# A change to a kernel

A Trainium2 kernel in Tile. Each change is traced through the code before it is run; then its result is given, and at the end why.

## The inputs

From the reference program:

~~~python
D_MODEL = 1024
BATCH = 1
SEQ = 512
DEPTH = 2
S5_WIDTH = D_MODEL // 2
S5_GROUP = 16
S5_GROUPS = S5_WIDTH // S5_GROUP
S5_STATE = 64
DT_MIN = 1e-3
DT_MAX = 1e-1
SB_WIDTH = D_MODEL - S5_WIDTH
SB_HEAD_DIM = 64
SB_HEADS = SB_WIDTH // SB_HEAD_DIM
SB_BLOCK = 128
EVEN_IN = S5_WIDTH + 3 * SB_WIDTH
CONV_WIDTH = D_MODEL
CONV_SIZE = 31
FFN_HIDDEN = 4 * D_MODEL
N_EVEN = (DEPTH + 1) // 2
N_ODD = DEPTH // 2
DEEPNORM_ALPHA = (2 * DEPTH) ** 0.25
DEEPNORM_BETA = (8 * DEPTH) ** -0.25
LN_EPS = 1e-5
kernel_name = "s5_stickbreak_conformer_deepnorm_hybrid"
~~~

The reference program's inputs, by name, type and shape:

~~~text
x: float32 [1, 512, 1024]
ln1_g: float32 [2, 1024]
ln1_b: float32 [2, 1024]
ln2_g: float32 [2, 1024]
ln2_b: float32 [2, 1024]
ffn_w1: float32 [2, 1024, 4096]
ffn_b1: float32 [2, 4096]
ffn_w2: float32 [2, 4096, 1024]
ffn_b2: float32 [2, 1024]
mix_w_in: float32 [1, 1024, 2048]
mix_b_in: float32 [1, 2048]
s5_lambda_re: float32 [1, 32, 64]
s5_lambda_im: float32 [1, 32, 64]
s5_log_dt: float32 [1, 32]
s5_b_re: float32 [1, 32, 64, 16]
s5_b_im: float32 [1, 32, 64, 16]
s5_c_re: float32 [1, 32, 16, 64]
s5_c_im: float32 [1, 32, 16, 64]
s5_d: float32 [1, 512]
s5_w_glu: float32 [1, 512, 1024]
s5_b_glu: float32 [1, 1024]
mix_w_out: float32 [1, 1024, 1024]
mix_b_out: float32 [1, 1024]
conv_w_pw1: float32 [1, 1024, 2048]
conv_b_pw1: float32 [1, 2048]
conv_w_dw: float32 [1, 31, 1024]
conv_b_dw: float32 [1, 1024]
conv_ln_g: float32 [1, 1024]
conv_ln_b: float32 [1, 1024]
conv_w_pw2: float32 [1, 1024, 1024]
conv_b_pw2: float32 [1, 1024]
~~~

## The kernel

This version passes the check below. Parts that the changes do not touch are left out, as marked.

~~~python
import math
from contextlib import ExitStack
import concourse.bass as bass
import concourse.tile as tile
from concourse import mybir
from concourse.masks import make_identity
from concourse._compat import with_exitstack
F32 = mybir.dt.float32
F32R = mybir.dt.float32r
I32 = mybir.dt.int32
AF = mybir.ActivationFunctionType
ALU = mybir.AluOpType
PSUM = bass.MemoryType.PSUM
P = 128
T = 512
H = 256
D = 1024
KT = D // P
ALPHA = 4.0 ** 0.25
EPS = 1e-5
MAGIC = 12582912.0
MASKED = -1e9
LOG2E = 1.4426950408889634
LN2HI = 0.693359375
LN2LO = -2.12194440e-4
INV2PI = 0.15915494309189535
C1 = 6.28125
C2 = 0.0019350051879882812
C3 = 3.0199159819e-07
TWOPI = 6.2831850
# ... lines 31 to 39 stand in the diff
NB = 6
NSLOT = 4
LEAD = 6
TOGETHER = {'fl1': 2}
LN_ON_V = "abcd"
ONE_SUM = "bd"
KEEP_FROM = 8
AHEAD = (5, 4)
FJ = 3
BEFORE = (1, 3, 1, 2)
MIX_BUFS = (3, 4, 1, 3, 3)
WARM = 24
QK_BUFS = (2, 2, 1, 1)
SP_BUFS = {"A": 1, "B": 2, "C": 2}
TABLES_FIRST = (0, 1, 2, 3)
ORDER = "q0 k0 v0 G0 s0 a0sB a0sC a0t q1 k1 y0 a0wB0 a0wC0 a0wC1 a0wB1 a0sA a0vC r G1 s1 a0wA0 v1 a0wA1 a0vB a1sC a1sB y1 q2 a0vA a1wC0 a1wC1 e0 G2 a1sA s2 k2 a1wB0 a0e a1t v2 a1wB1 a1vC y2 a1vB e1 a1wA0 a2sB a1wA1 q3 a1vA a1e e2 G3 a2sC s3 k3 a2wB1 a2t a2wC0 a2wC1 a2vC a2sA a2wB0 R y3 e3 v3 a3sC a2wA0 a2vB a2wA1 a3sB l0 a2vA a2e a3wC0 a3wC1 l1 a3t a3sA a3wB1 l2 l3 a3wA0 a3vC a3wB0 a3wA1 o0 o1 o2 o3 o4 o5 a3vB a3vA a3e o6 o7".split()
class Weights:
    def __init__(self, tc, ahead):
        self.tc, self.nc, self.ahead = tc, tc.nc, ahead
        self.slots, self.units, self.raw, self.urgent, self.fence, self.hold = [], [], None, True, None, False
        self.done, self.got, self.chunk, self.ready, self.kept = 0, 0, {}, {}, {}
        self.turn, self.quads, self.base = None, {}, 0
    def add_slots(self, pool, n):
        self.slots += [(pool, len(self.slots) + i) for i in range(n)]
    def fetch(self, i):
        key, src, nk, ncol, off, width = self.units[i]
        if key not in self.chunk:
            tag, bufs = (f"quad{i % 2}{i // 2 % 2}", 1) if key[0] == "f21" else ("raw", 2)
            pool = self.quad if key[0] == "f21" else self.raw
            self.chunk[key] = pool.tile([P, nk, width], F32, tag=tag, name=f"raw{i}", bufs=bufs)
            self.nc.sync.dma_start(self.chunk[key], src)
# ... lines 71 to 76 left out
    def _prep(self, n):
        nc = self.nc
        while self.done < min(n, len(self.units)):
            key, src, nk, ncol, off, width = self.units[self.done]
# ... lines 81 to 83 left out
            if key[0] == "split":
                w = tuple(pool.tile([P, nk, ncol], F32R, tag=f"w{x}{s}", name=f"w{x}{self.done}", bufs=1) for x in ("hi", "lo"))
                for x, d in zip(w, self.kept[key[1]]):
# ... lines 87 to 90 left out
            if key[0] == "quad":
                raw = self.operand(*key[1:])
            else:
                self.fetch(self.done)
                raw = self.chunk[key][:, :, off : off + ncol]
            hi = pool.tile([P, nk, ncol], F32R, tag=f"whi{s}", name=f"whi{self.done}", bufs=1)
            lo = pool.tile([P, nk, ncol], F32R, tag=f"wlo{s}", name=f"wlo{self.done}", bufs=1)
            if key[0] == "q":
                i0 = nc.scalar.mul(hi, raw, 0.125).ins
                i1 = nc.vector.scalar_tensor_tensor(lo, raw, 0.125, hi.bitcast(F32), op0=ALU.mult, op1=ALU.subtract).ins
            else:
                i0 = nc.scalar.copy(hi, raw).ins
                i1 = nc.vector.tensor_sub(lo, raw, hi.bitcast(F32)).ins
# ... lines 104 to 108 left out
    def load_quads(self, blk, w2, k0, nb):
        src = w2[k0 * P : (k0 + nb) * P].rearrange("(k e p) (f n) -> e f p k n", e=2, p=P, f=2)
        q = self.quads[blk] = {}
        for e, f in ((0, 0), (1, 0), (0, 1), (1, 1)):
            q[e, f] = self.quad.tile([P, nb // 2, T], F32, tag=f"quad{e}{f}", name=f"quad{blk}{e}{f}", bufs=1)
            self.nc.sync.dma_start(q[e, f], src[e, f])
    def operand(self, blk, i):
# ... lines 116 to 119 left out
        elif i == 6:
            sub(b11, b22, b11)
        elif i == 7:
            sub(b12, b22, b12)
        elif i == 4:
            sub(b21, b21, b11)
        return {1: b11, 2: b21, 5: b11, 6: b11, 3: b22, 7: b12, 4: b21}[i]
    def keep(self, i):
        w = self.next()
        self.kept[i] = tuple(self.tc.dram_tile([P, *w[0].shape[1:]], F32, name=f"kept{x}{i}") for x in "hl")
        for x, d in zip(w, self.kept[i]):
# ... lines 131 to 140 left out
def units_of(name, w, k0, nk, cols, width):
    ncol = 1024 // nk
    out = []
    for c in cols:
        base = c // width * width
        src = w[k0 * P : (k0 + nk) * P, base : base + width].rearrange("(k p) n -> p k n", p=P)
        out.append(((name, k0, base), src, nk, ncol, c - base, width))
# ... lines 148 to 152 left out
class Act:
    def __init__(self, tc):
        self.tc, self.nc, self.cur, self.load, self.run = tc, tc.nc, None, None, []
    def __call__(self, out, in_, func, **kw):
# ... lines 157 to 159 left out
        if want != self.cur:
            load = self.nc.scalar.preload_act_table_set(want).ins
            for name in self.run:
                self.tc.add_manual_dep(load, name, NOSYNC, reason="table set")
            self.cur, self.load, self.run = want, load, []
        ins = self.nc.scalar.activation(out, in_, func, **kw).ins
        self.tc.add_manual_dep(ins, self.load.name, NOSYNC, reason="table set")
        self.run.append(ins.name)
@with_exitstack
def kernel_body(ctx: ExitStack, tc: tile.TileContext, a: dict, out: bass.AP):
    nc = tc.nc
    act = Act(tc)
    V, S, G, PE = nc.vector, nc.scalar, nc.gpsimd, nc.tensor
# ... lines 173 to 176 left out
    def page(name, dt=F32R):
        return pgp.tile([P, T], dt, tag="pg", name=name, bufs=24)
    X = [const([P, T], f"X{j}") for j in range(KT)]
    ident = const([P, P], "ident")
    make_identity(nc, ident)
    cf = page("cf", F32)[:, :P]
# ... lines 183 to 186 left out
    V.memset(ones, 1.0 / D)
    V.memset(cf, -1.0)
    V.tensor_copy(negs, cf)
    G.affine_select(cf, cf, pattern=[[-1, P]], compare_op=ALU.is_ge, fill=0.0, base=0, channel_multiplier=1)
    V.tensor_copy(tri, cf)
    S.mul(never, ident, -MASKED)
    cb = const([P, 2], "cb")
    V.memset(cb[:, 0:1], EPS)
    V.memset(cb[:, 1:2], math.pi / 2)
    eps_c, hpi_c = cb[:, 0:1], cb[:, 1:2]
    vecs = ["s5_b_glu", "mix_b_out", "ln1_g", "ln1_b", "ln2_g", "ln2_b", "ffn_b1", "ffn_b2",
            "conv_b_pw1", "conv_b_dw", "conv_ln_g", "conv_ln_b", "conv_b_pw2"]
# ... lines 199 to 205 left out
    def pv(n, i):
        if n == "mix_b_in":
            return PB[:, i : i + 1]
        return PV[:, vrow[n] + i : vrow[n] + i + 1]
    def split(hi, lo, src):
        i0 = S.copy(hi, src).ins
        i1 = V.tensor_sub(lo, src, hi.bitcast(F32)).ins
        return i0.name, i1.name
    def gemm(ps, w, ksl, xs, c0, c1, start=True, stop=True):
        hi, lo = w
        n = len(xs)
        for k in range(n):
            xh, xl = xs[k]
            for i, (u, v) in enumerate(((hi, xh), (hi, xl), (lo, xh))):
                ins = PE.matmul(ps[:, c0:c1], u[:, k, ksl], v[:, c0:c1], start=start and k == 0 and i == 0,
# ... lines 221 to 223 left out
    wpool = wst.enter_context(tc.tile_pool(name="mw", bufs=1))
# ... lines 225 to 227 left out
    s5 = mix.enter_context(tc.tile_pool(name="s5", bufs=1))
    w_in, w_glu, w_out = a["mix_w_in"][0], a["s5_w_glu"][0], a["mix_w_out"][0]
    units = units_of("u", w_in, 0, 8, range(0, 512, 128), 128)
    for o in ORDER:
        if o[0] in "qkv":
            units += units_of(o[0], w_in, 0, 8, [512 * "-qkv".index(o[0]) + 128 * int(o[1])], 128)
        elif o in ("l0", "l2"):
            units += units_of("glu", w_glu, 0, 4, [128 * int(o[1])], 256)
            units += units_of("glu", w_glu, 0, 4, [512 + 128 * int(o[1])], 256)
        elif o in ("o0", "o2", "o4", "o6"):
            units += units_of("mo", w_out, 0, 4, [128 * int(o[1])], 256)
    units += units_of("mo", w_out, 4, 4, range(0, 2 * H, 256), 256)
# ... lines 240 to 260 left out
    W.raw, W.units = s5, units
# ... lines 262 to 291 left out
        ps = (mm if j % 2 else s5ps)(f"xT{j}")
# ... lines 293 to 325 left out
        V.tensor_scalar(o, x, s1, s2, op0=op0, op1=op1)
        return o
    def tt(o, x, y, op):
        V.tensor_tensor(o, x, y, op=op)
        return o
    def stt(o, x, s, y, op0, op1):
        V.scalar_tensor_tensor(o, x, s, y, op0=op0, op1=op1)
        return o
    def exps(x):
# ... lines 335 to 343 left out
        p2 = ki.bitcast(F32)
# ... lines 345 to 357 left out
    act(sn, th, AF.Sin, scale=0.5)
    act(ab, th, AF.Abs)
    act(cs, ab, AF.Sin, bias=hpi_c, scale=-0.5)
# ... lines 361 to 364 left out
    d2, t2 = small(), small()
# ... lines 366 to 432 left out
        V.tensor_tensor(fa, fa, fr, op=ALU.subtract)
        V.tensor_tensor(fa, fa, fb, op=ALU.add)
        ts(fr, fa, MAGIC, MAGIC, ALU.add, ALU.subtract)
        V.tensor_tensor(fa, fa, fr, op=ALU.subtract)
        tc_, ts_ = spage(f"tc{q}", "tabc", 4), spage(f"ts{q}", "tabs", 4)
        act(ts_, fa, AF.Sin, scale=TWOPI)
        act(fb, fa, AF.Abs)
        act(tc_, fb, AF.Sin, bias=hpi_c, scale=-TWOPI)
# ... lines 441 to 451 left out
    def halves(o, op, neg=False):
        def f(x, y):
            for h in range(2):
                hp = slice(h * 64, h * 64 + 64)
# ... lines 456 to 491 left out
    def s5_states(q):
# ... lines 493 to 500 left out
        m1, m2, m3, m4 = (spage(f"m{k}{q}") for k in range(4))
# ... lines 502 to 508 left out
        G.affine_select(dk, q4(r4, q).unsqueeze(2).broadcast_to([P, 4, P]), pattern=[[0, 4], [1, P]],
                        compare_op=ALU.is_gt, fill=0.0, base=0, channel_multiplier=0)
        flat = lambda x: x.rearrange("p r c -> p (r c)")
        V.tensor_tensor_scan(flat(m2), flat(dk), flat(m1), 0.0, op0=ALU.mult, op1=ALU.add)
        V.tensor_tensor_scan(flat(m4), flat(dk), flat(m3), 0.0, op0=ALU.mult, op1=ALU.add)
        n1, n2 = spage(f"n1{q}"), spage(f"n2{q}")
# ... lines 515 to 520 left out
    def s5_outputs(q):
# ... lines 522 to 527 left out
        for r in range(4):
            stt(U[:, 4 * q + r], U[:, 4 * q + r], DD[:, 4 * q + r : 4 * q + r + 1], yp[:, r * P : (r + 1) * P], ALU.mult, ALU.add)
        vv.append(U[:, 4 * q : 4 * q + 4])
    proj_last = []
    Cd = s5.tile([P, 2, 16, 16], F32, tag="Cd", name="Cd")
    def c_states(last):
        with tc.issue_after(last):
            for i in range(2):
                cp = zz(f"cp{i}")
                for b in range(4):
                    PE.transpose(cp[:, b * P : (b + 1) * P], Craw[i][:, b, :], ident)
                cv = cp.rearrange("p (r g q) -> p r g q", g=2, q=16)
                for h in range(2):
                    hp = slice(h * 64, h * 64 + 64)
                    V.tensor_copy(Cd[hp, i], cv[hp, :, h, :])
    def in_proj(tile_i, name):
        w = W.next()
        ps = mm(name)
        proj_last[:] = [gemm(ps, w, slice(0, P), xs, 0, T)]
        return ps, pv("mix_b_in", tile_i)
    Ud = [tc.dram_tile([P, T], F32, name=f"Ud{j}") for j in range(4)]
    for j in range(4):
        ps, b = in_proj(j, f"u{j}") if j else (u0, pv("mix_b_in", 0))
# ... lines 551 to 553 left out
        act(up.rearrange("p (t c) -> p c t", t=4), ps.rearrange("p (c t) -> p c t", t=4), AF.Identity, bias=b)
# ... lines 555 to 558 left out
    def rows_to_columns():
        rows = s5.tile([P, 2, P], F32, tag="sp", name="rows", bufs=6)
        G.memset(rows, 0.0)
        for n in vecs:
            src = a[n].rearrange("a (r f) -> (a r) f", f=P)
            r0, m = vrow[n], a[n].shape[0] * a[n].shape[1] // P
            done = 0
            while done < m:
                half, at = divmod(r0 + done, P)
                c = min(m - done, P - at)
                nc.sync.dma_start(rows[at : at + c, half, :], src[done : done + c])
                done += c
        rows_part.append(rows)
    rows_part = []
    def columns():
        rows, pvp = rows_part[0], mm("pvp")
        for i in range(2):
            PE.transpose(pvp[:, i * P : (i + 1) * P], rows[:, i, :], ident)
        V.tensor_copy(PV, pvp[:, :nrow])
    def projected(n, p):
        s = "qkv".index(n)
        ps, b = in_proj(4 + 4 * s + p, f"{n}{p}")
        t_ = att.tile([P, T], F32, tag=n, name=f"{n}{p}", bufs=QK_BUFS[s])
        act(t_, ps, AF.Identity, bias=b if s else bq8[:, p : p + 1])
        return t_
    cat = [None] * KT
    def attention(p):
        made = {}
        def turned(_):
            vps = mm(f"vt{p}")
            v_ = hq[f"v{p}"]
            for b in range(4):
                PE.transpose(vps[:, b * P : (b + 1) * P], v_[:, b * P : (b + 1) * P], ident)
            vt = made["vt"] = att.tile([P, 4, P], F32, tag="vt", name=f"vt{p}", bufs=QK_BUFS[3])
            S.copy(vt, vps.rearrange("p (b c) -> p b c", b=4))
        groups = {}
        for h in range(2):
            groups[f"A{h}"] = ((h, 0, 0),)
            groups[f"B{h}"] = ((h, 1, 0), (h, 3, 384))
            groups[f"C{h}"] = ((h, 2, 0),)
        at = {(h, kb): (g, o) for g, bl in groups.items() for h, kb, o in bl}
        zs, sps, ws_, summed = {}, {}, {}, [0, 0]
        def scores(c):
# ... lines 602 to 604 left out
            for pair in zip(groups[c + "0"], groups[c + "1"]):
                for h, kb, o in pair:
                    R = slice(64 * h, 64 * h + 64)
                    PE.matmul(zs[f"{c}{h}"][:, o : o + T - P * kb], k_[R, P * kb : P * kb + P], q_[R, P * kb :],
                              start=o == 0, stop=True, skip_group_check=True)
            for pair in zip(groups[c + "0"], groups[c + "1"]):
                for h, _, o in pair:
                    PE.matmul(zs[f"{c}{h}"][:, o : o + P], never, tri, start=False, stop=True, skip_group_check=True)
            for h in range(2):
                softened(f"{c}{h}")
        def softened(g):
            n = H if g[0] == "C" else T
# ... lines 617 to 619 left out
            act(sp, sp, AF.Exp, scale=-1.0)
            act(sp, sp, AF.Ln, bias=1.0)
            stt(sp, z, 0.0, sp, ALU.max, ALU.add)
            hi = att.tile([P, n], F32R, tag=f"sh{g[0]}", name=f"sh{p}{g}", bufs=SP_BUFS[g[0]])
            lo = att.tile([P, n], F32R, tag=f"sl{g[0]}", name=f"sl{p}{g}", bufs=SP_BUFS[g[0]])
            split(hi, lo, sp)
            sps[g] = (hi, lo)
        def weigh(g):
            for h, kb, o in groups[g]:
                for k2 in range(3, kb - 1, -1):
                    g2, o2 = at[h, k2]
                    n = T - P * k2
                    for i in range(2):
                        PE.matmul(zs[g][:, o + P * (k2 - kb) : o + P * (k2 - kb) + n], tri if k2 == kb else negs,
                                  sps[g2][i][:, o2 : o2 + n], start=False, stop=k2 == kb and i == 1, skip_group_check=True)
            n = H if g[0] == "C" else T
# ... lines 636 to 638 left out
        def values(c):
            if "av" not in made:
                made["av"] = psum("av", f"av{p}", MIX_BUFS[2])
            for (_, kb, o), _ in zip(groups[c + "0"], groups[c + "1"]):
                for h in range(2):
                    R = slice(64 * h, 64 * h + 64)
                    summed[h] += 1
                    PE.matmul(made["av"][R, P * kb :], made["vt"][:, kb, R], ws_[f"{c}{h}"][:, o : o + T - P * kb],
                              start=summed[h] == 1, stop=summed[h] == 4, skip_group_check=True)
        def closed(_):
            ch, cl = page(f"ch{p}"), page(f"cl{p}")
            split(ch, cl, made["av"])
# ... lines 651 to 654 left out
    def gelu(q):
        g1 = spage(f"g1{q}")
        act(g1, vv[q], AF.Square)
        ts(g1, g1, GELU_A, 1.0, ALU.mult, ALU.add)
        tt(g1, g1, vv[q], ALU.mult)
        act(g1, g1, AF.Tanh, scale=GELU_C)
        stt(g1, g1, 1.0, vv[q], ALU.add, ALU.mult)
        for t in range(4):
            nc.sync.dma_start(Yd[q].rearrange("(r f) (t c) -> t f r c", r=4, t=4)[t], g1[32 * t : 32 * t + 32])
        yf = att.tile([P, T], F32, tag="wt", name=f"yf{q}", bufs=MIX_BUFS[4])
        nc.sync.dma_start(yf, Yd[q])
        yh, yl = page(f"yh{q}"), page(f"yl{q}")
        act(yh, yf, AF.Copy, scale=0.5)
        stt(yl, yf, 0.5, yh.bitcast(F32), ALU.mult, ALU.subtract)
        ys.append((yh, yl))
    glu_ws = []
    def glu(m):
# ... lines 672 to 674 left out
        sl = slice(m % 2 * P, (m % 2 + 1) * P)
# ... lines 676 to 679 left out
        act(sg, pg_, AF.Sigmoid, bias=pv("s5_b_glu", 4 + m))
        o = spage(f"go{m}").rearrange("p r c -> p (r c)")
        stt(sg, pv_, pv("s5_b_glu", m), sg, ALU.add, ALU.mult)
        V.tensor_copy(o.rearrange("p (c t) -> p t c", t=4), sg.rearrange("p (t c) -> p t c", t=4))
        ch, cl = page(f"gh{m}"), page(f"gl{m}")
        split(ch, cl, o)
        cat[m] = (ch, cl)
    mo_w = []
    def mixed(j):
        if j % 2 == 0:
            mo_w[:] = [W.next()]
        ps = mm(f"acmo0{j}")
        gemm(ps, mo_w[0], slice(j % 2 * P, (j % 2 + 1) * P), cat[0:4], 0, T)
        stt(X[j], X[j], ALPHA, ps, ALU.mult, ALU.add)
    hq, heads = {}, {}
    def mixer_step(o):
# ... lines 696 to 698 left out
        elif k == "a":
# ... lines 700 to 704 left out
    before, traced = None, nc.cur_bb.bb.instructions
    for o in ORDER:
        at = len(traced)
        if o in "rR":
            (columns if o == "R" else rows_to_columns)()
        else:
            mixer_step(o)
        for ins in traced[at:]:
            if ins.engine == PE.engine:
                if before:
                    tc.add_manual_dep(ins, before, NOSYNC, reason="order of the mixer")
                before = ins.name
    def accum(nps, xk, name, ncol, first=True, cols=((0, T),), keep=lambda j: ()):
        nj = ncol // P
        ws = []
        for c0, c1 in cols:
            for j in range(KT):
                if len(ws) <= j // nj:
                    ws.append(W.next())
                ps = nps(f"ac{name}{c0}{j}")
                gemm(ps, ws[j // nj], slice((j % nj) * P, (j % nj + 1) * P), xk, c0, c1)
                x = X[j][:, c0:c1]
                if first:
                    stt(x, x, ALPHA, ps[:, c0:c1], ALU.mult, ALU.add)
                else:
                    tt(x, x, ps[:, c0:c1], ALU.add)
                for k in keep(j):
                    W.keep(k)
    mix.close()
    wp2 = wst.enter_context(tc.tile_pool(name="w2", bufs=1))
    hst = ExitStack()
    hid = hst.enter_context(tc.tile_pool(name="hid", bufs=1, side="right"))
# ... lines 737 to 749 stand in the diff
        return [(page(f"{name}h{j}"), page(f"{name}l{j}")) for j in range(KT)]
    units = units_of("mo", w_out, 4, 4, range(H * 2, D, 256), 512)
    later = []
    for j in range(0, D, 128):
        later += units_of("pw1", a["conv_w_pw1"][0], 0, 8, [j], 256)
        later += units_of("pw1", a["conv_w_pw1"][0], 0, 8, [D + j], 256)
    later += units_of("pw2", a["conv_w_pw2"][0], 0, 8, range(0, D, 128), 256)
    later += units_of("f1l", a["ffn_w1"][1], 0, 8, range(0, LEAD * P, 128), 256)
    kept = [k for j in range(0, 16, 4) for k in (j, j + 2, j + 1, j + 3)] + list(range(16, 24 + LEAD))
    keep_at, n = {}, 0
    for layer in range(2):
        if layer:
            units += [(("split", i), None, 8, 128, 0, 0) for i in range(24 + LEAD)]
            at_turn = len(W.units) + len(units)
        k0 = 0
        for nb in FFN_BLOCKS[layer]:
            if layer:
                units += units_of("f11", a["ffn_w1"][1], 0, 8, range(max(k0, LEAD) * P, (k0 + nb) * P, 128), 128)
                if nb == NB:
                    units += [(("quad", k0, i), None, nb // 2, T, 0, 0) for i in ORDER7]
                else:
                    for c in (0, T):
                        for k, n_ in ((0, 3), (3, 3), (6, 2)):
                            src = a["ffn_w2"][1][(k0 + k) * P : (k0 + k + n_) * P, c : c + T].rearrange("(k p) n -> p k n", p=P)
                            units.append((("f21", k0 + k, c), src, n_, T, 0, T))
                k0 += nb
                continue
            for m in range(k0, k0 + nb, 4):
                units += units_of("f10", a["ffn_w1"][0], 0, 8, range(m * P, min(m + 4, k0 + nb) * P, 128), 256)
# ... lines 779 to 782 left out
            for j in range(0, KT, 4):
                units += units_of("f20", a["ffn_w2"][0], k0, nb, range(j * P, (j + 4) * P, 128), 256)
                if k0 + nb < 32:
# ... lines 786 to 789 left out
            k0 += nb
    W.add_slots(wp2, 5)
    W.raw, W.urgent, W.ahead = wp2, False, 5
    W.units += units
    class LN:
        def __init__(self, name):
            self.n, self.s = name, {}
        def add(self, j, ys, c0, c1):
# ... lines 798 to 800 left out
            else:
                if (c0, 0) not in self.s:
                    self.s[c0, 0] = tmp(f"s{self.n}{c0}")[:, c0:c1]
                tt(self.s[c0, 0], self.s[c0], y, ALU.add)
                self.s[c0] = self.s[c0, 0]
        def colmean(self, srcs, c0, c1, nm, other):
            last = other() if other else None
            ps = stp(f"{nm}p{self.n}{c0}")[:, c0:c1]
            with tc.issue_after(last) if last else ExitStack():
                for i, src in enumerate(srcs):
                    PE.matmul(ps, ones, src, start=i == 0, stop=i == len(srcs) - 1)
            return ps
        def norm(self, ys, c0, c1, others=(None, None)):
            return self.scale(self.centre(ys, c0, c1, others[0]), c0, c1, others[1])
        def centre(self, ys, c0, c1, other=None):
            mu = self.colmean([self.s[c0]], c0, c1, "m", other)
            sq = []
            for j, y in enumerate(ys):
                tt(y[:, c0:c1], y[:, c0:c1], mu, ALU.subtract)
                sq.append(tmp(f"sq{self.n}{c0}{j}")[:, c0:c1])
                act(sq[j], y[:, c0:c1], AF.Square)
            for j in range(0, KT, 2):
# ... lines 823 to 826 left out
        def scale(self, sq, c0, c1, other=None):
            var = self.colmean(sq, c0, c1, "v", other)
            r, t_ = tmp(f"r{self.n}{c0}")[:, c0:c1], tmp(f"t{self.n}{c0}")[:, c0:c1]
            rsqrt(r, t_, var)
            return r
    def rsqrt(r, t_, var):
        act(r, var, AF.Abs_reciprocal_sqrt, bias=eps_c)
        stt(t_, var, EPS, r, ALU.add, ALU.mult)
        tt(t_, t_, r, ALU.mult)
        stt(r, t_, -3.0, r, ALU.add, ALU.mult)
    def ln_to_x(ln, c0, c1, g, b, xs, others):
        r = ln.norm(X, c0, c1, others)
        for j in range(KT):
            y, (xh, xl) = X[j][:, c0:c1], (t_[:, c0:c1] for t_ in xs[j])
            stt(y, y, pv(g[0], g[1] + j), r, ALU.mult, ALU.mult)
            bj = pv(b[0], b[1] + j)
            la = act(xh, y, AF.Identity, bias=bj)
            lv = V.scalar_tensor_tensor(xl, y, bj, xh.bitcast(F32), op0=ALU.add, op1=ALU.subtract).ins
        W.fence = (la.name, lv.name)
    def res_bias(name, b, nxt):
        o = const([P, KT], name)
        stt(o, PV[:, vrow[b[0]] + b[1] : vrow[b[0]] + b[1] + KT], ALPHA,
            PV[:, vrow[nxt[0]] + nxt[1] : vrow[nxt[0]] + nxt[1] + KT], ALU.mult, ALU.add)
        return o
    class Tail:
        def __init__(self, xk, ln, bias):
            self.xk, self.ln, self.bias, self.done = xk, ln, bias, 0
            self.ws = [W.next() for _ in range(len(xk))]
            W.fence = None
        def run(self, n):
            nj = KT // len(self.xk)
            for _ in range(n):
                h, j = divmod(self.done, KT)
                c0, c1 = HALVES[h]
                ps = nps(f"tl{self.ln.n}{c0}{j}")
                last = gemm(ps, self.ws[j // nj], slice((j % nj) * P, (j % nj + 1) * P), self.xk, c0, c1)
                x = X[j][:, c0:c1]
                if self.bias is None:
                    tt(x, ps[:, c0:c1], x, ALU.add)
                else:
                    stt(x, ps[:, c0:c1], self.bias[:, j : j + 1], x, ALU.add, ALU.add)
                self.ln.add(j, X, c0, c1)
                self.done += 1
            return last
    class Lead:
# ... lines 872 to 874 left out
        def run(self, n):
            for _ in range(n):
                W.hold = True
                self.held.append((W.next(), nps(f"{self.name}{len(self.held)}")))
                W.hold = False
                w, ps = self.held[-1]
                last = gemm(ps, w, slice(0, P), self.xs, *HALVES[0])
            return last
        def finish(self):
# ... lines 884 to 887 left out
            for k, (xh, xl) in enumerate(self.xs):
                for (hi, lo), ps in self.held[:n]:
                    for i, (u, v) in enumerate(((hi, xh), (hi, xl), (lo, xh))):
                        PE.matmul(ps[:, c0:c1], u[:, k, :], v[:, c0:c1], start=k == 0 and i == 0, stop=k == KT - 1 and i == 2)
            for w, ps in self.held[n:]:
                gemm(ps, w, slice(0, P), self.xs, c0, c1)
# ... lines 894 to 897 left out
    def tail_norm_lead(xk, name, bias, g, b, lead_n, lead_name, then=None, early=0):
        ln = LN(name)
        t = Tail(xk, ln, bias)
        if then:
            then(t)
        t.run(KT - t.done)
# ... lines 904 to 906 left out
        t.run(2 * KT - t.done)
        ln_to_x(ln, *HALVES[1], g, b, xs, [lambda n=n: lead.run(n) for n in BEFORE[2:]])
        return xs, lead.finish()
    def ffn1(layer, bi, k0, nb, xs, fps, first=()):
        hs = []
        for i in range(nb):
            m = k0 + i
            if i < len(first):
                ps = first[i]
            else:
                ps = fps(f"f{layer}{m}")
                gemm(ps, W.next(), slice(0, P), xs, 0, T)
            r = tmp(f"fr{layer}{m}")
            act(r, ps, AF.Relu, bias=pv("ffn_b1", 32 * layer + m))
            tt(r, r, r, ALU.mult)
            pg_ = page if (i < 4) == (bi % 2 == 0) else hpage
            hh, hl = pg_(f"hh{layer}{m}"), pg_(f"hl{layer}{m}")
            split(hh, hl, r)
            hs.append((hh, hl))
            for k in keep_at.get(("f", m), ()) if layer == 0 else ():
                W.keep(k)
        return hs
    rb = [const([P, KT], "rb0"), res_bias("rb1", ("ln1_b", 0), ("ffn_b2", 0)), res_bias("rb2", ("ln2_b", 0), ("conv_b_pw2", 0)),
          res_bias("rb3", ("ln1_b", 8), ("ffn_b2", 8))]
    for n in ("ln1_g", "ln2_g", "conv_ln_g"):
        c = PV[:, vrow[n] : vrow[n] + a[n].shape[0] * KT]
        ts(c, c, -0.5, None, ALU.mult, ALU.bypass)
    V.tensor_copy(rb[0], PV[:, vrow["mix_b_out"] : vrow["mix_b_out"] + KT])
# ... lines 935 to 940 stand in the diff
            nc.sync.dma_start(wn, a["conv_w_dw"][0][:, f * T : (f + 1) * T])
            ps = stp(f"wd{f}")
# ... lines 943 to 951 stand in the diff
            taps()
        hs = ffn1(0, bi, k0, nb, xs, nps, first if bi == 0 else ())
        if bi < len(FFN_BLOCKS[0]) - 1:
            accum(nps, hs, f"f0{bi}", 1024 // nb, bi == 0, keep=lambda j: keep_at.get(("a", k0, j), ()))
        k0 += nb
# ... lines 957 to 963 stand in the diff
        if j < 2:
            ps[j] = first[2 * j : 2 * j + 2]
        elif (j, c0) not in valued:
            ws[j], ps[j] = ws[j] or (W.next(), W.next()), (nps(f"pv{j}{c0}"), nps(f"pg{j}{c0}"))
        vps, gps = ps[j]
        if j >= 2:
            if (j, c0) not in valued:
                gemm(vps, ws[j][0], slice(0, P), xs, c0, c1)
            valued.add((j, c0))
            if only_value:
                return
            gemm(gps, ws[j][1], slice(0, P), xs, c0, c1)
        sg = tmp(f"csg{j}{c0}")
        act(sg[:, c0:c1], gps[:, c0:c1], AF.Sigmoid, bias=pv("conv_b_pw1", 8 + j))
        hp = hps[j]
# ... lines 979 to 1038 stand in the diff
            if ins.engine in (PE.engine, V.engine, S.engine):
                if ins.engine in queue:
                    tc.add_manual_dep(ins, queue[ins.engine].name, NOSYNC, reason="order of the convolution")
                queue[ins.engine] = ins
    def scaled_x():
        for i in range(KT):
            act(X[i], X[i], AF.Identity, bias=rb[2][:, i : i + 1], scale=ALPHA)
    def add(j, halves):
        for c0, c1 in halves:
            ln.add(j, [x and x[0] for x in acc], c0, c1)
    norms, split_done = {}, {}
    def centred(h):
        norms[h] = ln.centre([x[0] for x in acc], *HALVES[h])
    def scaled_var(h):
        norms[h] = ln.scale(norms[h], *HALVES[h])
        cs_[:] = cs_ or new_x("cs")
    def normalised(h, j0, j1):
        c0, c1 = HALVES[h]
        def out(j):
            split_done[h, j] = split(cs_[j][0][:, c0:c1], cs_[j][1][:, c0:c1], acc[j][0][:, c0:c1])
        for j in range(j0, j1):
            y = acc[j][0][:, c0:c1]
            tt(y, y, norms[h], ALU.mult)
            if j:
                out(j - 1)
            act(y, y, AF.Silu, bias=pv("conv_ln_b", j), scale=pv("conv_ln_g", j))
        if j1 == KT:
            out(KT - 1)
            if h == 0:
                W.fence = split_done[h, FJ]
    def step(o, t=None):
        if o == "t":
            t.run(1)
            return
        k, j, (c0, c1) = o[0], int(o[1]), HALVES[int(o[2])] if len(o) > 2 else (0, T)
        if k == "g":
            W.ahead = AHEAD[j >= n]
            glu_tile(j, c0, c1)
        elif k == "u":
# ... lines 1078 to 1090 stand in the diff
            taps_dve(j, c0, c1)
            add(j, ((c0, c1),) if len(o) > 2 else HALVES)
        elif k == "M":
            centred(j)
        elif k == "Q":
            scaled_var(j)
        elif k == "n":
            part[o] = part.get(o, 0) + 2
            normalised(j, part[o] - 2, part[o])
        else:
            parts = PARTS[len(o) > 2]
            part[o] = part.get(o, 0) + 1
            taps_dve(j, c0, c1, part[o] - 1, parts)
            if part[o] == parts:
                add(j, ((c0, c1),) if len(o) > 2 else HALVES)
    def run(order, t=None):
        for o in order:
            at = len(traced)
            step(o, t)
            in_order(at)
    split_at = CONV_ORDER.index("t")
    run(CONV_ORDER[:split_at])
    def the_rest(t):
        run(CONV_ORDER[split_at:], t)
    W.ahead = AHEAD[0]
    f1 = {}
    def turn():
        wst.close()
        hst.close()
        f1.update((x, ctx.enter_context(tc.tile_pool(name=f"f1{x}", bufs=1, reuse_waits="tile"))) for x in "s1 s2 raw s3 a1 s4 a2 a0 q b w".split())
        W.slots, W.base, W.raw, W.ahead = [], W.done, f1["raw"], NSLOT - 1
# ... lines 1122 to 1126 left out
    xs, first = tail_norm_lead(cs_, "d", None, ("ln1_g", 8), ("ln1_b", 8), LEAD, "fl1", the_rest, 3)
    XT = [None] * KT
    nb_last = FFN_BLOCKS[1][-1]
    def residual():
        for j in range(KT):
            act(X[j], X[j], AF.Identity, bias=rb[3][:, j : j + 1], scale=ALPHA)
        for f in range(2):
            pss = [(stp if f and b < 2 else nps)(f"xt{b}{f}") for b in range(4)]
            for b in range(4):
                for i in range(4):
                    PE.transpose(pss[b][:, i * P : (i + 1) * P], X[4 * f + i][:, b * P : (b + 1) * P], ident)
            for b in range(4):
                XT[2 * b + f] = X[4 * f + b]
                S.copy(X[4 * f + b], pss[b])
    R1 = [page(f"R1{t}", F32) for t in range(2)]
    def rect(m, ps):
        r = page(f"r1{m}", F32)
        act(r, ps, AF.Relu, bias=pv("ffn_b1", 32 + m))
        return r
    def hidden(m):
        ps = stp(f"f1{m}")
        gemm(ps, W.next(), slice(0, P), xs, 0, T)
        return ps
    def split_part(hi, lo, src):
        S.copy(hi, src)
        V.tensor_sub(lo, src, hi.bitcast(F32))
    def pair(m, pss):
        q = f1["q"].tile([P, 8, H], F32, tag="q", name=f"q{m}", bufs=2)
        hi, lo = (f1[f"a{m // 2 % 3}"].tile([P, 7, H], F32R, tag=f"a{x}", name=f"a{x}{m}", bufs=1) for x in "hl")
# ... lines 1156 to 1166 left out
    def seven(blk, As, first):
        bank = {}
        for i in ORDER7:
            wh, wl = W.next()
            chain = {3: 5, 7: 6, 4: 6}.get(i, i)
            for t in range(2):
                if chain == i:
                    bank[i, t] = nps(f"s{blk}{i}{t}")
                ps = bank[chain, t]
                c = slice(t * P, (t + 1) * P)
                for p, (ah, al) in enumerate(As):
                    uh, ul = ah[:, PLACE[i], c], al[:, PLACE[i], c]
                    for n_, (u, v) in enumerate(((uh, wh), (ul, wh), (uh, wl))):
                        PE.matmul(ps, u, v[:, p, :], start=chain == i and p == 0 and n_ == 0, stop=p == len(As) - 1 and n_ == 2,
                                  skip_group_check=True)
            for t in range(2):
                ps = bank[chain, t]
                if i == 1:
                    if first:
                        S.copy(R1[t], ps)
# ... lines 1187 to 1192 left out
    for bi, nb in enumerate(FFN_BLOCKS[1][:-1]):
        if bi:
            W.load_quads(k0, a["ffn_w2"][1], k0, nb)
        As = [pair(m, first[m : m + 2] if bi == 0 else None) for m in range(k0, k0 + nb, 2)]
# ... lines 1197 to 1199 left out
        k0 += nb
    hs = []
    for i in range(nb_last):
# ... lines 1203 to 1206 left out
        hs.append(tuple(x[:, i % 3, :] for x in hl_))
# ... lines 1208 to 1210 left out
    for i, n in enumerate(("ln2_g", "ln2_b")):
        for f in range(2):
            t_ = page(f"gb{i}{f}", F32)
            nc.sync.dma_start(t_, a[n][1:2, f * T : (f + 1) * T].broadcast_to([P, T]))
            gb.append(t_)
    for t_ in gb[:2]:
        act(t_, t_, AF.Copy, scale=-0.5)
    moments = {}
    def part(ps, b, k, w):
        hh, hl = (t_[:, b * P : (b + 1) * P] for t_ in hs[k])
        wh, wl = (t_[:, k % 3, :] for t_ in w)
        for i, (u, v) in enumerate(((hh, wh), (hl, wh), (hh, wl))):
            PE.matmul(ps, u, v, start=k == 0 and i == 0, stop=k == nb_last - 1 and i == 2)
    sts = [f1["b"].tile([P, 2, 6], F32, tag="bst", name=f"bst{b}", bufs=4) for b in range(4)]
    pss = [nps(f"h{b}0") for b in range(4)]
    for k in range(nb_last):
        if k % 3 == 0:
            w = W.next()
        for b in range(4):
            part(pss[b], b, k, w)
    def added(b, f, ps):
        tt(XT[2 * b + f], XT[2 * b + f], ps, ALU.add)
        V.bn_stats(sts[b][:, f, :], XT[2 * b + f])
# ... lines 1234 to 1236 left out
    def block(b):
        mv = f1["b"].tile([P, 4], F32, tag="bmv", name=f"bmv{b}", bufs=2)
        ps = nps(f"h{b}1")
        for k in range(nb_last):
            part(ps, b, k, ws[k // 3])
        added(b, 1, ps)
        V.bn_aggr(mv[:, 0:2], sts[b])
        rsqrt(mv[:, 2:3], mv[:, 3:4], mv[:, 1:2])
        moments[b] = mv
    def finish(b):
        mv = moments[b]
        ys = [XT[2 * b + f] for f in range(2)]
        for f, y in enumerate(ys):
            stt(y, y, mv[:, 0:1], gb[f], ALU.subtract, ALU.mult)
        for f, y in enumerate(ys):
            stt(y, y, mv[:, 2:3], gb[2 + f], ALU.mult, ALU.add)
# ... lines 1253 to 1258 left out
_INS = ["x", "ln1_g", "ln1_b", "ln2_g", "ln2_b", "ffn_w1", "ffn_b1", "ffn_w2", "ffn_b2", "mix_w_in", "mix_b_in",
        "s5_lambda_re", "s5_lambda_im", "s5_log_dt", "s5_b_re", "s5_b_im", "s5_c_re", "s5_c_im", "s5_d", "s5_w_glu",
        "s5_b_glu", "mix_w_out", "mix_b_out", "conv_w_pw1", "conv_b_pw1", "conv_w_dw", "conv_b_dw", "conv_ln_g",
# ... lines 1262 to 1279 left out
~~~

## The check

Each version is built for the chip and then run in the instruction-level simulator with its race detector on. The run must end, and the outputs must be finite and agree with the reference within bounds. A version can fail by a data race, a semaphore race, a deadlock, NaN or inf, wrong values, a read of memory that it has not written, or a refusal by the build. The simulator fills memory that was never written with NaN and refuses most reads of bytes that still belong to an earlier tile. Tile gives a tile its slot at its first write; tiles of one tag take their slots in the order in which the code first writes them, while other ready work may be reordered; a deadlock over slots is found when the kernel is built.

## Change 1, to the kernel above

~~~diff
--- before.py
+++ after.py
@@ -31,9 +31,11 @@
 GELU_C = 0.7978845608028654
 GELU_A = 0.044715
 CONV = 31
-PE_TAPS = ((0, 0, 24, 0, 0, 24, 31, 31), (0, 0, 0, 0, 12, 0, 31, 31))
-PARTS = (5, 4)
-CONV_ORDER = "d2 g0 g1 v0 v0 g2 v1 v0 v0 g3 p2 v1 c2 x0 v1 v1 v0 g4 m2 f2 v1 v3 v3 g5 d5 v3 g6 p5 d7 d6 v3 c5 v3 g70 m5 f5 p6 v40 d4 v40 c6 v40 u71 m6 f6 v40 p70 c70 v41 m70 f70 p41 M0 g71 v41 Q0 c41 p71 m41 n0 n0 n0 n0 v41 t c71 v41 t m71 f71 t M1 Q1 n1 n1 n1 n1".split()
+PE_BLOCKS = (0, 0, 0, 3, 8, 8, 8, 8)
+PARTS = (10, 4)
+CONV_ORDER = ("w3 w4 g0 v0 v0 g1 v0 v0 v0 v0 v0 g2 v0 w5 v0 v0 v1 g3 h3 v1 v1 v1 w6 v1 g4 h4 v1 v1 x0 v1 w7 v1 v1 g5 h5 p30 p40 "
+              "v20 v20 v20 v20 g6 h6 p50 v30 v30 f40 v30 g70 h70 p31 p41 v30 f50 p60 f60 p70 f70 u71 M0 g71 h71 v21 p51 v21 p61 Q0 v21 p71 v21 "
+              "n0 n0 n0 n0 v31 t f41 v31 t f51 f61 v31 t v31 f71 t M1 Q1 n1 n1 n1 n1").split()
 SPLIT_TILES = 1
 FFN_BLOCKS = ((8, 8, 8, 8), (6, 6, 6, 6, 8))
 ORDER7 = (1, 2, 5, 6, 3, 7, 4)
@@ -737,13 +739,13 @@
     nps_ = ctx.enter_context(tc.tile_pool(name="nps", bufs=6, space=PSUM))
     sps_ = ctx.enter_context(tc.tile_pool(name="stp", bufs=2, space=PSUM))
     HALVES = ((0, H), (H, T))
-    PAD = CONV - 1
+    PAD = CONV
     def nps(name):
         return nps_.tile([P, T], F32, tag="n", name=name)
     def stp(name):
         return sps_.tile([P, T], F32, tag="st", name=name)
     def hpage(name, dt=F32R, w=T):
-        return hid.tile([P, PAD + T + 2], dt, tag="hid", name=name, bufs=16)[:, :w]
+        return hid.tile([P, PAD + T + 1], dt, tag="hid", name=name, bufs=16)[:, :w]
     def tmp(name, dt=F32):
         return hid.tile([P, T], dt, tag="tmp", name=name, bufs=8)
     def new_x(name):
@@ -935,6 +937,7 @@
     xs, first = tail_norm_lead(cat[4:8], "a", rb[0], ("ln1_g", 0), ("ln1_b", 0), LEAD, "fl0")
     wdw = hid.tile([P, KT, CONV], F32, tag="wdw", name="wdw")
     mask = hid.tile([P, 32], F32, tag="mask", name="mask")
+    w4 = hid.tile([P, KT, 32], F32, tag="w4", name="w4")
     def taps():
         for f in range(2):
             wn = tmp(f"wn{f}")[:CONV]
@@ -943,9 +946,21 @@
             for i in range(4):
                 PE.transpose(ps[:, i * 32 : i * 32 + CONV], wn[:, i * P : (i + 1) * P], ident[:CONV, :CONV])
             V.tensor_copy(wdw[:, 4 * f : 4 * f + 4, :], ps[:, :P].rearrange("p (i t) -> p i t", t=32)[:, :, :CONV])
-        tt(mask, ident[:, :32], ident[:, 32:64], ALU.add)
-        tt(mask, mask, ident[:, 64:96], ALU.add)
-        tt(mask, mask, ident[:, 96:], ALU.add)
+        ps = stp("w4p")
+        for f in range(2):
+            rows = tmp(f"wr{f}")[:32].rearrange("r (t c) -> r t c", c=32)
+            if f == 0:
+                V.memset(rows[:, 0:1, :], 0.0)
+            nc.sync.dma_start(rows[:, 1 - f :, :], a["conv_w_dw"][0][(0, 15)[f] : (15, 31)[f]].rearrange("t (r c) -> r t c", c=32))
+            byc = tmp(f"wq{f}")[:32]
+            V.tensor_copy(byc.rearrange("r (b c q) -> r b c q", c=32, q=4), rows.rearrange("r (b q) c -> r b c q", q=4))
+            for b in range(4):
+                PE.transpose(ps[:, 128 * f + 32 * b : 128 * f + 32 * b + 32], byc[:, b * P : (b + 1) * P], ident[:32, :32])
+        V.tensor_copy(w4.rearrange("p j (b g) -> p j b g", g=4), ps[:, :H].rearrange("p (b j g) -> p j b g", b=8, g=4))
+        quarter = ident.rearrange("p (c q) -> p q c", q=4)
+        tt(mask, quarter[:, 0], quarter[:, 1], ALU.add)
+        tt(mask, mask, quarter[:, 2], ALU.add)
+        tt(mask, mask, quarter[:, 3], ALU.add)
     k0 = 0
     for bi, nb in enumerate(FFN_BLOCKS[0]):
         if bi == 1:
@@ -957,7 +972,7 @@
     xs, first = tail_norm_lead(hs, "b", rb[1], ("ln2_g", 0), ("ln2_b", 0), 4, "pl")
     acc = [None] * KT
     hps = [None] * KT
-    cps, qs, valued = {}, {}, set()
+    cps, valued = {}, set()
     def glu_tile(j, c0=0, c1=T, only_value=False):
         if c0 == 0 and (j, c0) not in valued:
             hps[j] = hpage(f"hp{j}", F32, PAD + T)
@@ -979,60 +994,55 @@
         if c0 == 0:
             V.memset(hp[:, :PAD], 0.0)
         stt(hp[:, PAD + c0 : PAD + c1], vps[:, c0:c1], pv("conv_b_pw1", j), sg[:, c0:c1], ALU.add, ALU.mult)
-    def part_of(t, g):
-        return slice(32 * g, 32 * g + 32), slice(32 * (t % 4), 32 * (t % 4) + 32)
-    def taps_32(j, c0=0, c1=T):
-        n = PE_TAPS[c0 > 0][j]
-        if not n:
-            return
-        if not Ds[j]:
-            diagonals(j)
-        cps[j, c0] = [nps(f"cw{j}{c0}{g}")[:, c0:c1] for g in range(4)]
-        for t in range(n):
+    def weights_4(j):
+        nb = PE_BLOCKS[j]
+        n, z = 4 * nb, len(Ws)
+        if z % 2 == 0:
+            rooms.append(wp2.tile([P, 8, 256], F32, tag="raw", name=f"W4{j}", bufs=2))
+        Ws[j] = rooms[-1][:, z % 2 * 4 : z % 2 * 4 + 4].rearrange("p a b -> p (a b)")[:, : 32 * n].rearrange("p (t c) -> p t c", c=32)
+        V.tensor_tensor(Ws[j], mask.unsqueeze(1).broadcast_to([P, n, 32]), w4[:, j, :n].unsqueeze(2).broadcast_to([P, n, 32]), op=ALU.mult)
+    def spread(j, c0=0, c1=T):
+        if c0 == 0:
+            Hs[j] = [hpage(f"H{j}{g}", F32, T + 28) for g in range(4)]
+        b0, b1 = c0 and c0 + 28, c1 + 28
+        for g in range(4):
+            src = hps[j][32 * g : 32 * g + 32, b0:b1]
+            src = bass.AP(src.tensor, src.offset, [src.ap[0], [1, 4], [1, b1 - b0]])
+            nc.sync.dma_start(Hs[j][g][:, b0:b1], src)
+    def taps_128(j, c0=0, c1=T):
+        nb = PE_BLOCKS[j]
+        if c0 == 0:
+            cps[j] = nps(f"cw{j}")
+        for b in range(nb):
             for g in range(4):
-                R, C = part_of(t, g)
-                PE.matmul(cps[j, c0][g][C, :], Ds[j][t // 16][R, t % 16, :], hps[j][R, t + c0 : t + c1], start=t < 4, stop=t >= n - 4,
-                          tile_position=(R.start, C.start))
-    def diagonals(j):
-        most = max(PE_TAPS[0][j], PE_TAPS[1][j])
-        Ds[j] = [hpage(f"D{j}{i}", F32, T).rearrange("p (t c) -> p t c", c=32) for i in range(-(-most // 16))]
-        for i, D in enumerate(Ds[j]):
-            m = min(16, most - 16 * i)
-            V.tensor_tensor(D[:, :m], mask.unsqueeze(1).broadcast_to([P, m, 32]),
-                            wdw[:, j, 16 * i : 16 * i + m].unsqueeze(2).broadcast_to([P, m, 32]), op=ALU.mult)
-    def copies(j, c0=0, c1=T):
-        qs[j, c0] = [hpage(f"cq{j}{c0}{g}", F32, T)[:, c0:c1] for g in range(4)]
-        for q, ps_ in zip(qs[j, c0], cps[j, c0]):
-            S.copy(q, ps_)
-    def merge(j, c0=0, c1=T):
-        cps[j, c0] = stp(f"cn{j}{c0}")[:, c0:c1]
-        for g in range(4):
-            PE.matmul(cps[j, c0][32 * g : 32 * g + 32, :], mask, qs[j, c0][g], start=True, stop=True, tile_position=(0, 32 * g))
+                PE.matmul(cps[j][32 * g : 32 * g + 32, c0:c1], Ws[j][:, 4 * b + g, :], Hs[j][g][:, 4 * b + c0 : 4 * b + c1],
+                          start=b == 0, stop=b == nb - 1, tile_position=(0, 32 * g))
     def taps_dve(j, c0=0, c1=T, part=0, parts=1):
-        hp, n = hps[j], PE_TAPS[c0 > 0][j]
+        hp, nb = hps[j], PE_BLOCKS[j]
+        n = max(0, 4 * nb - 1)
         if c0 == 0 and part == 0:
             acc[j] = page(f"cy{j}", F32), hpage(f"cz{j}", F32) if n < CONV else None
         y, z = (x and x[:, c0:c1] for x in acc[j])
         if n == CONV:
-            act(y, cps[j, c0], AF.Identity, bias=pv("conv_b_dw", j))
+            act(y, cps[j][:, c0:c1], AF.Identity, bias=pv("conv_b_dw", j))
             return
         if part == 0:
             t = CONV - 1
-            act(y, hp[:, t + c0 : t + c1], AF.Identity, bias=pv("conv_b_dw", j), scale=wdw[:, j, t : t + 1])
+            act(y, hp[:, t + 1 + c0 : t + 1 + c1], AF.Identity, bias=pv("conv_b_dw", j), scale=wdw[:, j, t : t + 1])
             t = CONV - 2
-            last["opened"] = act(z, hp[:, t + c0 : t + c1], AF.Copy, scale=wdw[:, j, t : t + 1])
+            last["opened"] = act(z, hp[:, t + 1 + c0 : t + 1 + c1], AF.Copy, scale=wdw[:, j, t : t + 1])
         todo = list(enumerate(range(CONV - 3, n - 1, -1)))
         for i, t in todo[len(todo) * part // parts : len(todo) * (part + 1) // parts]:
             o = (y, z)[i % 2]
-            stt(o, hp[:, t + c0 : t + c1], wdw[:, j, t : t + 1], o, ALU.mult, ALU.add)
+            stt(o, hp[:, t + 1 + c0 : t + 1 + c1], wdw[:, j, t : t + 1], o, ALU.mult, ALU.add)
         if part == parts - 1:
             tt(y, y, z, ALU.add)
             if n:
-                tt(y, y, cps[j, c0], ALU.add)
+                tt(y, y, cps[j][:, c0:c1], ALU.add)
     ln = LN("c")
     n = KT - SPLIT_TILES
     ws, ps, last = [None] * KT, [None] * KT, {}
-    Ds, part, cs_ = [None] * KT, {}, []
+    Ws, Hs, rooms, part, cs_ = {}, {}, [], {}, []
     queue, traced = {}, nc.cur_bb.bb.instructions
     def in_order(at):
         for ins in traced[at:]:
@@ -1078,13 +1088,11 @@
             W.ahead = AHEAD[j >= n]
             glu_tile(j, c0, c1, True)
         elif k == "p":
-            taps_32(j, c0, c1)
-        elif k == "d":
-            diagonals(j)
-        elif k == "c":
-            copies(j, c0, c1)
-        elif k == "m":
-            merge(j, c0, c1)
+            taps_128(j, c0, c1)
+        elif k == "w":
+            weights_4(j)
+        elif k == "h":
+            spread(j, c0, c1)
         elif k == "x":
             scaled_x()
         elif k == "f":
~~~

### Trace

1. The hunks in order.
 - Constants: `PE_TAPS` becomes `PE_BLOCKS = (0, 0, 0, 3, 8, 8, 8, 8)`, `PARTS` becomes (10, 4), and `CONV_ORDER` is new.
 - `PAD` goes from 30 to 31; the `hid` tile width stays 544 (31+512+1).
 - `w4` is added: a [128, 8, 32] F32 tile in `hid`, 1024 bytes per partition.
 - `taps()` fills `w4` through tags `tmp` and `st`; `mask` is built from interleaved quarters of `ident`.
 - `qs` goes, and `taps_32`, `diagonals`, `copies` and `merge` give way to `weights_4` (tag `raw` of `wp2`), `spread` (four `hid` slots per tile, DMA) and `taps_128` (one `nps` bank per tile).
 - `taps_dve` shifts its indices by one; `step` maps the letters `w`, `h` and `p`.

2. Is the tap arithmetic right after `PAD` moves? Sample x[t] stands at hp[31+t]. Tap k needs x[t+k-30], which is hp[t+k+1]. `taps_dve` reads `hp[:, t + 1 + c0 : ...]`, which agrees. For k=30 and c1=512 the end is 543 = PAD+T, inside the 543 written columns. For j=3, n = 4*3-1 = 11, so the vector side takes taps 11..30 and the PE slots 0..11 take taps -1..10, the first with weight zero. The counts meet with no gap.

3. Who writes `w4`? With f=0, `rows[:, 0:1, :]` is zeroed and slots 1..15 get taps 0..14. With f=1, slots 0..15 get taps 15..30. `byc` puts slot 4b+q, channel c at column 128b+4c+q. The transpose of [32, 128] lands at partition 4c+q, column 128f+32b+r, and r = 4j+g. The copy to `p j b g` therefore gives w4[4c+q, j, 4b+g] = tap 4b+q-1 of channel 128j+32g+c. All 256 PSUM columns are written by eight transposes, and only `ps[:, :H]` is read. Both `tmp` tiles are filled in full (512 columns, 32 rows). The mask sum gives 1 where p//4 equals c, which matches 4c+q.

4. Does `spread` read outside the tile? For c0=0, c1=512: b0=0, b1=540, with a last shift of 3, so column 542 is the last and 543 columns exist. For c0=0, c1=256 the range ends at 287 = PAD+256, exactly what the first half of the GLU has written. For c0=256: 284..540, ending at 543. The destination columns 0..284 and 284..540 tile together. `taps_128` on the first half with b=7 reads 28..284; on the second it reads 284..540. All are filled. The source is [32, 4, L] against a [128, L] destination; later dims step one element inside the partition, which the Trainium skill permits for an SBUF-side DMA as long as the run stays in the tensor. Whether the builder accepts the differing shapes is not printed.

5. PSUM: does a second half spoil the first? `cps[j]` is one bank; p30 starts with start=True on columns 0:256, and p31 later starts on 256:512 of the same bank and quadrant. The Trainium skill's PSUM page says such a flag clears bits over the bank and not the data. The first half's group has already ended, so its sums stay and nothing accumulates onto them later. Groups g write separate quadrants. This closes.

6. Which slots does `weights_4` take? Quoted: `if z % 2 == 0: rooms.append(wp2.tile([P, 8, 256], F32, tag="raw", name=f"W4{j}", bufs=2))`, with `z = len(Ws)` taken before the entry is added. Walking `CONV_ORDER`: w3 z=0, room W43; w4 z=1, same room; w5 z=2, room W45; w6 z=3, same room; w7 z=4, room W47. That is three rooms on a tag of two slots. Each half is 4*256 = 1024 columns, and 32*n is 384 for j=3 and 1024 for the others, so the sizes fit.

7. Is a `raw` slot free of weight loads? The pw1, pw2 and leading f1 units come back in layer 1 as `("split", i)`, which read `kept` and not `raw`. At best, then, both slots are free for rooms, and any load still in the tag only makes matters tighter.

8. Can W47 be written when w7 comes? It needs W43 or W45 released, so every reader of one must be finished. Readers of W43 are p30, p31, p40 and p41. Readers of W45 are the p5 and p6 steps. In `CONV_ORDER` the words after w7 are "v1 v1 g5 h5 p30 p40 v20 ... g6 h6 p50 ... g70 h70 p31 p41". No `p` step at all precedes w7, so neither room is released before it.

9. Could PE run ahead to p41 while the vector engine waits at w7? `in_order` chains PE, V and S: `tc.add_manual_dep(ins, queue[ins.engine].name, NOSYNC, reason="order of the convolution")`. So p41 is behind p50 on PE. p50 is `taps_128(5, 0, 256)` and reads `Hs[5]`, written by h5, which reads `hps[5]`. That tile is written by `stt(hp[:, PAD + c0 : PAD + c1], ...)` of g5 on V, and g5 comes after w7 in the order. V's chain holds that `stt` behind the `V.tensor_tensor(Ws[j], ...)` of w7.

10. Closing the loop: w7 (V) waits for the release of W43, which waits for p41 (PE); p41 is behind p50; p50 needs H5; H5 needs g5's `stt`; that is behind w7. The other room is no escape: W45 is read by p50 and later p51, p61, which need the same H5. The cycle has no timing in it.

11. Remaining: `hid` slots. At g5 the live ones are hp2, hp3, H3 (4) and H4 (4); hp4 is free after h4, and hp5 with H5 brings 15 of 16. Later H6 waits for H3 at p31, which does not need H6. No further certain fault appears. The space total cannot be formed from the printed lines; growth is 1 KiB.

12. Weighing: the index arithmetic, the weight layout and the PSUM use hold. The third W4 room on a two-slot tag, asked for before any reader of the first two can finish, closes a cycle on every schedule that honours the chain. It should be met when the kernel is built, as a deadlock over slots, before any value is computed.

Verdict before the run: it deadlocks (chance of passing: 5 in 100).

### Result

The version deadlocked.

~~~text
DeadlockException: Deadlock detected!
Tile whi144_7232 (needed by I-7234, InstDMACopy from kernel.py::89) is waiting for a slot of tag 'whi0' of pool 'mw' (bufs=1); all of that tag's slots are held by whi136_6375.
Tile wlo144_7233 (needed by I-7235, InstDMACopy from kernel.py::89) is waiting for a slot of tag 'wlo0' of pool 'mw' (bufs=1); all of that tag's slots are held by wlo136_6376.
Tile whi145_7236 (needed by I-7238, InstDMACopy from kernel.py::89) is waiting for a slot of tag 'whi1' of pool 'mw' (bufs=1); all of that tag's slots are held by whi137_6472.
Tile wlo145_7237 (needed by I-7239, InstDMACopy from kernel.py::89) is waiting for a slot of tag 'wlo1' of pool 'mw' (bufs=1); all of that tag's slots are held by wlo137_6473.
Tile whi146_7240 (needed by I-7242, InstDMACopy from kernel.py::89) is waiting for a slot of tag 'whi2' of pool 'mw' (bufs=1); all of that tag's slots are held by whi138_6476.
Tile wlo146_7241 (needed by I-7243, InstDMACopy from kernel.py::89) is waiting for a slot of tag 'wlo2' of pool 'mw' (bufs=1); all of that tag's slots are held by wlo138_6477.
Tile whi147_7244 (needed by I-7246, InstDMACopy from kernel.py::89) is waiting for a slot of tag 'whi3' of pool 'w2' (bufs=1); all of that tag's slots are held by whi139_6624.
Tile wlo147_7245 (needed by I-7247, InstDMACopy from kernel.py::89) is waiting for a slot of tag 'wlo3' of pool 'w2' (bufs=1); all of that tag's slots are held by wlo139_6625.
Tile W47_6458 (needed by I-6459, InstTensorTensor from kernel.py::1003) is waiting for a slot of tag 'raw' of pool 'w2' (bufs=2); all of that tag's slots are held by W43_6155, W45_6271.
Tile whi148_7248 (needed by I-7250, InstDMACopy from kernel.py::89) is waiting for a slot of tag 'whi4' of pool 'w2' (bufs=1); all of that tag's slots are held by whi140_6628.
Tile wlo148_7249 (needed by I-7251, InstDMACopy from kernel.py::89) is waiting for a slot of tag 'wlo4' of pool 'w2' (bufs=1); all of that tag's slots are held by wlo140_6629.
[cut]
~~~

## Trying a fix

Step 10's loop: `W47_6458` waits in the cut message for `raw`, held by `W43_6155` and `W45_6271`. Tile 3 needs 384 columns, so `tmp` holds it. The order shows two like shortages: before `p70`, 17 `hid` tiles for 16 slots; at `g71`, seven `nps` banks for six.

~~~diff
--- before.py
+++ after.py
@@ -35,6 +35,6 @@
 PARTS = (10, 4)
 CONV_ORDER = ("w3 w4 g0 v0 v0 g1 v0 v0 v0 v0 v0 g2 v0 w5 v0 v0 v1 g3 h3 v1 v1 v1 w6 v1 g4 h4 v1 v1 x0 v1 w7 v1 v1 g5 h5 p30 p40 "
-              "v20 v20 v20 v20 g6 h6 p50 v30 v30 f40 v30 g70 h70 p31 p41 v30 f50 p60 f60 p70 f70 u71 M0 g71 h71 v21 p51 v21 p61 Q0 v21 p71 v21 "
-              "n0 n0 n0 n0 v31 t f41 v31 t f51 f61 v31 t v31 f71 t M1 Q1 n1 n1 n1 n1").split()
+              "v20 v20 v20 v20 g6 h6 p50 v30 v30 f40 v30 g70 h70 p31 p41 v30 f50 p51 p60 f60 p70 f70 f41 u71 M0 g71 h71 v21 v21 p61 Q0 v21 p71 v21 "
+              "n0 n0 n0 n0 v31 t v31 t f51 f61 v31 t v31 f71 t M1 Q1 n1 n1 n1 n1").split()
 SPLIT_TILES = 1
 FFN_BLOCKS = ((8, 8, 8, 8), (6, 6, 6, 6, 8))
@@ -997,8 +997,12 @@
     def weights_4(j):
         nb = PE_BLOCKS[j]
-        n, z = 4 * nb, len(Ws)
-        if z % 2 == 0:
-            rooms.append(wp2.tile([P, 8, 256], F32, tag="raw", name=f"W4{j}", bufs=2))
-        Ws[j] = rooms[-1][:, z % 2 * 4 : z % 2 * 4 + 4].rearrange("p a b -> p (a b)")[:, : 32 * n].rearrange("p (t c) -> p t c", c=32)
+        n = 4 * nb
+        if j < 4:
+            room = tmp(f"W4{j}")
+        else:
+            if j % 2 == 0:
+                rooms.append(wp2.tile([P, 8, 256], F32, tag="raw", name=f"W4{j}", bufs=2))
+            room = rooms[-1][:, j % 2 * 4 : j % 2 * 4 + 4].rearrange("p a b -> p (a b)")
+        Ws[j] = room[:, : 32 * n].rearrange("p (t c) -> p t c", c=32)
         V.tensor_tensor(Ws[j], mask.unsqueeze(1).broadcast_to([P, n, 32]), w4[:, j, :n].unsqueeze(2).broadcast_to([P, n, 32]), op=ALU.mult)
     def spread(j, c0=0, c1=T):
~~~

Tiles 4 to 7 fill exactly two `raw` rooms, and `W43` leaves `tmp` at `p31`, before `M0` asks for its squares. `p51` ahead of `p70` frees `H5` for the last `H7` tile; `f41` ahead of `g71` frees the bank of tile 4. The sum of the second half changes order only. The left-out lines of `LN.add` and the peak of `tmp` remain risks, as does the new DMA shape, whose values have never been checked. Chance of passing: 72 in 100.

The patched version passed the check.

The run confirms that the build now ends and the outputs agree, so the DMA shape is accepted too; the patched version was not run on a chip. The third `raw` room is gone, which cures that fault. Moving `p51` and `f41` follows from counts of the code that no run tested alone, so their need is not proven. The move gives up the later place of `p51` and changes the order of a sum.

## Why change 1 failed

A tag with bufs=2 cannot give a third tile a slot until every use of one of the two tiles that hold the slots has ended. Here `W47` waits for `W43` or `W45`, and each of them has a use that sits behind the write of `W47`. The message names the three tiles; the path back from their readers to that write comes from the code. The stalled `whi`/`wlo` tiles are likely consequences. Before the change `weights_4` did not exist: `diagonals` kept the products in `hid` tiles, and the convolution opened no room in `raw`.

On a chip. The build stops while the instructions are being ordered, so no program exists and nothing reaches a chip.

The trace in hindsight. Steps 6, 8, 9 and 10 decided it. Step 12 is false in "before any reader of the first two can finish". By the chain of step 9, p30 and p40 on the tensor engine follow g5's matmuls and do not need its `stt`, so nothing printed stops them. p31 and p41, both behind p50, are the readers of `W43` that cannot finish. Step 10 is false in a detail: p61 reads `Hs[6]`, not `Hs[5]`, and so does p60, a reader of `W45` that it leaves out. `W45` stays held all the same, because its reader p50 needs `Hs[5]`.

Step 7 rested partly on left-out lines; the result settles that `W43` and `W45` held both slots. Step 4 left the builder's view of the differing DMA shapes open. The patched version keeps them and passes, so the check accepts them.

Step 11 stops its `hid` count too early and makes no count for the `nps` banks, so its "No further certain fault appears" does not agree with the counts. When p70 comes in the unpatched order, hp2, cz2, hp3, cz3, hp7 and four tiles each of H5, H6 and H7 are wanted, 17 against 16. At g71 the five `cw` banks, of j = 3 to 7, and the two of tile 7 make seven against six. Both are counts from the code; no run showed either as a fault of its own.

To carry over. When a change stores operands in tiles of a shared tag, count the tiles the issue order opens against `bufs`. For each tile beyond that number, check that at least one of the tiles that hold the slots has no use left that sits behind the new write, through the enforced per-engine orders, the data dependences and other waits for slots together. Carry the count to the end of the order, for each tag that the change touches.
